# A change to a kernel

A Trainium2 kernel in raw Bass. Each change is traced through the code before it is run; then its result is given, and at the end why.

## The inputs

From the reference program:

~~~python
D_MODEL = 1024
BATCH = 1
SEQ = 512
DEPTH = 2
GROUP_WIDTH = 256
MIX_WIDTH = 4 * GROUP_WIDTH
Q_BLOCK = 128
EPS = 1e-6
D_FF = 2816
A_HEADS = 4
A_HEAD_DIM = 64
IDX_HEADS = 8
IDX_DIM = 32
TOPK_MAX = 256
REL_BUCKETS = 32
REL_MAX_DIST = 128
B_HEADS = 4
B_KEY_DIM = 32
B_VAL_DIM = 64
B_GATE_RANK = 16
B_GATE_TAU = 16.0
B_CHUNK = 64
C_CHANNELS = 256
C_KERNEL = 31
D_HEADS = 4
D_Q_RANK = 256
D_KV_RANK = 128
D_NOPE = 64
D_ROPE = 32
D_V = 64
D_QK = D_NOPE + D_ROPE
ROPE_THETA = 10000.0
IN_WIDTHS = (
    A_HEADS * A_HEAD_DIM, A_HEADS * A_HEAD_DIM, A_HEADS * A_HEAD_DIM,
    IDX_HEADS * IDX_DIM, IDX_DIM, IDX_HEADS,
    B_HEADS * B_KEY_DIM, B_HEADS * B_KEY_DIM, B_HEADS * B_VAL_DIM,
    B_GATE_RANK, B_HEADS * B_VAL_DIM,
    2 * C_CHANNELS,
    D_Q_RANK, D_KV_RANK, D_ROPE,
)
IN_WIDTH = sum(IN_WIDTHS)
N_EVEN = (DEPTH + 1) // 2
N_ODD = DEPTH // 2
HEAD_DIM = 64
ATT_HEADS = D_MODEL // (2 * HEAD_DIM)
ATT_WIDTH = ATT_HEADS * HEAD_DIM
ATT_BLOCK = 128
def setup_inputs(seed=0):
    out = dict(first_inputs(seed))
    for name, value in second_inputs(seed + 1).items():
        if name != "x":
            out[name + "_2"] = value
    return out
def setup_inputs(seed=0):
    import zlib
    import numpy as np
    out = dict(_drawn_inputs(seed))
    spreads = {}
    factors = {'a_q_norm': 6.361,
     'a_k_norm': 6.045,
     'd_qa_norm': 6.422,
     'd_kva_norm': 2.993,
     'd_q_norm': 6.984,
     'd_k_norm': 7.126,
     's5_a_re_2': 200.0,
     'rg_conv_b_2': 4.158,
     'rg_b_r_2': 64.0,
     'rg_b_i_2': 42.476,
     's5_a_im_2': 56.68,
     's5_log_dt_2': 60.368,
     's5_b_re_2': 64.0,
     's5_b_im_2': 64.0,
     's5_c_re_2': 64.0,
     's5_c_im_2': 64.0}
    for name, (base, spread) in spreads.items():
        noise = np.random.default_rng([zlib.crc32(name.encode()), seed]).standard_normal(out[name].shape)
        drawn = base * np.exp(spread * noise) if base else spread * noise
        out[name] = __import__('jax').numpy.asarray(drawn.astype(out[name].dtype))
    for name, factor in factors.items():
        out[name] = (out[name] * factor).astype(out[name].dtype)
    return out
~~~

## The kernel

This version passes the check below. Parts that the changes do not touch are left out, as marked.

~~~python
import math
from itertools import count
import numpy as np
import concourse.bass as bass
from concourse import mybir
from contextlib import ExitStack
F32 = mybir.dt.float32
F32R = mybir.dt.float32r
I32 = mybir.dt.int32
ALU = mybir.AluOpType
ACT = mybir.ActivationFunctionType
AX = mybir.AxisListType
P = 128
SEQ = 512
TB = SEQ // P
D = 1024
KD = D // P
FF = 2816
NF = FF // P
DEPTH = 2
# ... lines 21 to 25 left out
IDX_HEADS, IDX_DIM = 8, 32
B_HEADS, B_KEY, B_VAL, B_CHUNK, B_RANK = 4, 32, 64, 64, 16
NCH = SEQ // B_CHUNK
TAPS = 31
D_HEADS, D_NOPE, D_ROPE, D_V = 4, 64, 32, 64
D_QK = D_NOPE + D_ROPE
E_HEADS, E_DIM, E_ROPE = 8, 64, 16
# ... lines 33 to 38 left out
WCOL, _at = {}, 0
for _n, _c in _w.items():
    WCOL[_n] = _at
# ... lines 42 to 104 left out
for _n, _v in shape_constants().items():
# ... lines 106 to 121 left out
    return out, at
R1, NR1 = row_starts(ROWS1)
# ... lines 124 to 157 stand in the diff
E_SEQ = []
_bu = _yy = 0
for _b, (_n, _c) in enumerate(E_BLOCKS):
    for _c in range(2):
# ... lines 162 to 171 left out
while _yy < NST:
    if _bu < NST:
        E_SEQ.append(("bu", _bu))
        _bu += 1
    E_SEQ.append(("yy", _yy))
# ... lines 177 to 187 stand in the diff
class Stage:
    def __init__(self, before, loads, result, ffn):
        self.loads, self.result, self.is_ffn = loads, result, ffn
        self.units, self.splits, self.results, self.ffns, self.slots, self.in_turn = before
    def after(self):
        n = len(self.loads)
        return (self.units + n, self.splits + 1, self.results + self.result, self.ffns + self.is_ffn,
                [self.slots[q] + sum(self.loads[q::SLOTS]) for q in range(SLOTS)], n % SLOTS == 0)
    def loaded(self, n):
        q = n % SLOTS
        return 16 * (self.slots[q] + sum(self.loads[q:n + 1:SLOTS]))
# ... lines 199 to 209 stand in the diff
N_ROW_DMAS = len(ROWS1) + DEPTH * (len(LAYER_ROWS) + 3) + len(ROWS2) + 1 + 2
class Sem:
    def __init__(self, h, per, start):
        self.h, self.per, self.start = h, per, start
    def by(self, layer, k):
        return self.start + layer * self.per + k
# ... lines 216 to 218 left out
def program(nc, I, out):
    ctx = ExitStack()
    with ctx:
# ... lines 222 to 225 left out
        def over(name, shape, base, skip=0):
            return nc.alloc_sbuf_tensor_at(name, shape, F32R, offset=at[base] + skip)
        def sem(name, per=0, start=0):
            return Sem(ctx.enter_context(nc.semaphore(name)), per, start)
        x = sb("x", [P, KD, SEQ])
        xn = sb("xn", [P, KD, SEQ])
        y = xn
        wring = sb("wring", [P, 2, KD, 256])
# ... lines 234 to 243 left out
        hpad = sb("hpad", [P, 2, TAPS - 1 + SEQ])
        att_diag = sb("att_diag", [P, TB, B_HEADS, P])
        sb("xn_more", [P, 2, SEQ])
        small = sb("small", [P, 64])
# ... lines 248 to 258 stand in the diff
        gup = sb("gup", [B_RANK, P])
        pb = [ctx.enter_context(nc.psum_tensor(f"bank{i}", [P, SEQ], F32)) for i in range(8)]
        bias_dram = nc.dram_tensor("bias_by_distance", [A_HEADS, BIAS_N], F32, kind="Internal")
# ... lines 262 to 267 left out
        def T(n):
            return arena[:, n, :]
        def W(n):
            return scratch[:, n, :]
        ident = C("ident")
        SQ, RT = 22, 30
        sg = arena[:, 44:46, :]
# ... lines 275 to 281 stand in the diff
        t_hraw, t_hsq, t_hr, t_hn = [0, 1], [2, 36], [37, 39], [40, 41]
# ... lines 283 to 285 left out
        t_score = 33
# ... lines 287 to 293 stand in the diff
        def p_buf(units, u):
            return T(((11, 12, 21) if units is HYB_UNITS else (34, 35, 36))[u % 3])
# ... lines 296 to 334 left out
        norm_ps = sem("norm_ps", 3)
# ... lines 336 to 343 stand in the diff
        unit_ps = sem("unit_ps")
        xn_hi_ready = sem("xn_hi_ready")
        xn_lo_ready = sem("xn_lo_ready")
        sg_ready = sem("sg_ready", 0, 2)
        h_full = sem("h_full", 0, 2)
# ... lines 349 to 355 stand in the diff
        idx_acc = sem("idx_acc", NIDX)
        idx_mask = sem("idx_mask", 3)
        top_max = sem("top_max", 3 * TOPK // 8)
# ... lines 359 to 365 stand in the diff
        mn_ps = sem("mn_ps", 7)
# ... lines 367 to 474 left out
        def sp_free(sp, st, q, used):
            if used is not None:
                sp.e.wait_ge(w_used.h, used - 1 + q // 2)
            elif st.units:
                sp.e.wait_ge(unit_ps.h, st.free(q))
        def sp_ffn(sp, st, gate, up, down):
# ... lines 481 to 492 left out
            with sp.e.Fori(0, NF // SLOTS) as i:
                for q in range(SLOTS):
                    sp.e.wait_ge(unit_ps.h, u0 + SLOTS * i + (q + 1))
                    sp.e.dma_start(wunit[:, q, :].unsqueeze(1), d[:, bass.ds(SLOTS * i + q, 1), :]).then_inc(u_in[q].h, 16)
# ... lines 497 to 502 stand in the diff
                if n < SLOTS:
                    sp_free(sp, st, n, used)
                else:
                    sp.e.wait_ge(unit_ps.h, st.units + n - SLOTS + 1)
                sp.e.dma_start(wunit[:, n % SLOTS, :], d[:, k, :]).then_inc(u_in[n % SLOTS].h, 16)
        @block.sync
        def _(e):
            sp = Eng(e)
# ... lines 511 to 513 left out
            e.dma_start(relb[0:32, :], I["rel_bias"]).then_inc(relb_in.h, 16)
            for tb in range(TB):
                e.dma_start(arena[:, 2 * tb:2 * tb + 2, :],
                            I["x"][0, tb * P:(tb + 1) * P, :].rearrange("p (a c) -> p a c", a=2)).then_inc(token_dma.h, 16)
# ... lines 518 to 544 stand in the diff
            sp.e.wait_ge(unit_ps.h, STAGES["out", "even"].units)
            for q, n in enumerate(("s5_b_re_2", "s5_b_im_2")):
                e.dma_start(T(e_bst)[:, q * 256:(q + 1) * 256].rearrange("p (j c) -> p j c", c=SSM_C),
                            I[n][0].rearrange("(j q) p c -> (q p) j c", q=2)).then_inc(s5_in.h, 16)
            for q, n in enumerate(("s5_c_re_2", "s5_c_im_2")):
                cd = T(e_cst + q).rearrange("p (t d s) -> p t d s", t=4, d=2)
                src = I[n][0].rearrange("(t g) c s -> (g c) t s", t=4)
                for d in range(2):
                    e.dma_start(cd[:, :, d, :], src).then_inc(s5_in.h, 16)
            e.dma_start(T(e_pos).bitcast(I32), bass.AP(I["positions_2"].tensor, 0, [[0, P], [1, SEQ]])).then_inc(s5_in.h, 16)
# ... lines 555 to 561 stand in the diff
                    a = E_BLOCKS[b][1]
                    e.dma_start(wring[:, n % 2], win[:, :, a:a + 256]).then_inc(w_in_sem[n % 2].h, 16)
# ... lines 564 to 569 left out
            win = I["od_w_in_2"][0].rearrange("(k p) n -> p k n", p=P)
# ... lines 571 to 582 left out
            for tb in range(TB):
                sp.e.wait_ge(fin_sb.h, 2 * tb + 2)
                e.dma_start(out[0, tb * P:(tb + 1) * P, :].rearrange("p (a c) -> p a c", a=2),
                            arena[:, 2 * tb:2 * tb + 2, :]).then_inc(token_dma.h, 16)
            sp.e.wait_ge(token_dma.h, 2 * 16 * TB)
        def pe_norm(pe, n):
            for k in range(KD):
# ... lines 590 to 599 stand in the diff
            for m in range(KD):
                mm = split_product(down_bank(m), slot, m, hi, lo, False, stop)
# ... lines 602 to 604 left out
        def pe_ffn(pe, st):
# ... lines 606 to 635 left out
            with pe.e.Fori(0, NF // SLOTS - 1) as i:
                for q in range(SLOTS):
                    pe.e.wait_ge(u_lo.h, u0 + SLOTS * i + (SLOTS + q + 1))
                    pe.e.wait_ge(h_lo_ready.h, f * NF + SLOTS * i + (SLOTS + q + 1))
                    hi, lo = [t[:, bass.ds(SLOTS * i + (SLOTS + q), 1), :].rearrange("p a c -> p (a c)") for t in (h_hi, h_lo)]
# ... lines 641 to 645 left out
        def pe_out(pe, st, order, free):
            for n, k in enumerate(order):
                pe.e.wait_ge(u_lo.h, st.units + n + 1)
                pe.e.wait_ge(xn_lo_ready.h, st.splits * KD + n + 1)
                if n:
                    down_unit(n % SLOTS, xn_hi[:, k, :], xn_lo[:, k, :], n == KD - 1)
                else:
                    for m in (0, 2, 3, 4, 5, 6, 7, 1):
# ... lines 654 to 665 stand in the diff
                    if ni == 0:
                        pe.e.wait_ge(z_sb.h, z_sb.by(pe.l, Z_POS["ik"] + 1))
                    r = 32 * (h % 4)
                    N = (tb + 1) * P
# ... lines 670 to 711 stand in the diff
                if i >= 3:
                    pe.e.wait_ge(mn_ln.h, mn_ln.by(pe.l, i - 2))
                nc.tensor.matmul(pb[1 + i % 3][:, :], C("blk64"), T(t_zsq[i]), start=True, stop=True).then_inc(mn_ps.h, 1)
            pe.e.wait_ge(zsq.h, zsq.by(pe.l, 6))
            pe.e.wait_ge(mn_ln.h, mn_ln.by(pe.l, 2))
            nc.tensor.matmul(pb[2][:, :], C("mean256"), T(t_zsq[4]), start=True, stop=False)
            nc.tensor.matmul(pb[2][:, :], C("mean256"), T(t_zsq[5]), start=False, stop=True).then_inc(mn_ps.h, 1)
# ... lines 719 to 724 stand in the diff
                    tb = 2 * q + r
# ... lines 726 to 889 left out
                eng.e.wait_ge(ez_sb.h, len(E_Z))
# ... lines 891 to 897 stand in the diff
                    _, b, c, n, i = t
                    s = b % 2
                    bank = pb[nz % 2]
# ... lines 901 to 1003 left out
        def _(e):
# ... lines 1005 to 1028 left out
            for h in range(A_HEADS):
                nc.tensor.matmul(pb[h][:, :], C("flip"), arena[:, 8 + h, :], start=True, stop=True).then_inc(pro_ps.h, 1)
            pe.e.wait_ge(pro_sb.h, 4 + 2 + A_HEADS)
            for l in range(DEPTH):
                pe.l = l
# ... lines 1034 to 1040 stand in the diff
                pe_norm(pe, l * 3 + 2)
                pe_ffn(pe, STAGES["ffn2", l])
            pe.l = DEPTH
# ... lines 1044 to 1069 left out
        def act_norm(act, n, st=None):
            nc.scalar.preload_act_table_set(LN_EXP)
            for k in range(KD):
                act.e.wait_ge(x_ready.h, n * KD + (k + 1))
                nc.scalar.activation(T(SQ + k), x[:, k, :], ACT.Square).then_inc(sq_done.h, 1)
            if st:
                for q in range(2):
                    act.e.wait_ge(u_in[q].h, st.loaded(q))
                    split_unit(q)
            act.e.wait_ge(norm_ps.h, n + 1)
            nc.scalar.activation(T(RT), pb[6][:, :], ACT.Ln, bias=C("eps")).then_inc(norm_ln.h, 1)
            act.e.wait_ge(norm_ln.h, n + 1)
            nc.scalar.activation(T(RT), T(RT), ACT.Exp, scale=-0.5).then_inc(norm_r.h, 1)
            if st:
# ... lines 1084 to 1090 stand in the diff
            f = st.ffns
            with act.e.Fori(0, NF // 2) as i:
# ... lines 1093 to 1106 left out
            with act.e.Fori(0, NF // SLOTS) as i:
                for q in range(SLOTS):
                    s = (q + 2) % SLOTS
                    act.e.wait_ge(u_in[s].h, st.loaded(2 * NF + 2 + q) + 16 * i)
                    split_unit(s)
        def rstd(act, src, dst, ln, r, k):
# ... lines 1113 to 1123 stand in the diff
                    _, tb, h = t
                    N = (tb + 1) * P
# ... lines 1126 to 1155 stand in the diff
            act.e.wait_ge(cur_ready.h, cur_ready.by(act.l, 4))
            gb = cur[:, RL["b_gate_bias"]:RL["b_gate_bias"] + 1]
            nc.scalar.activation(W(w_mn), pb[0][:, :], ACT.Identity, bias=gb).then_inc(g_abs.h, 1)
            nc.scalar.activation(T(t_ab), pb[0][:, :], ACT.Abs, bias=gb).then_inc(g_abs.h, 1)
            act.e.wait_ge(g_abs.h, g_abs.by(act.l, 2))
            nc.scalar.activation(T(t_ab), T(t_ab), ACT.Exp, scale=-1.0).then_inc(g_abs.h, 1)
            act.e.wait_ge(g_abs.h, g_abs.by(act.l, 3))
            nc.scalar.activation(T(t_ab), T(t_ab), ACT.Ln, bias=1.0).then_inc(g_abs.h, 1)
            bank = [1, 2, 3, 1, 2, 3]
# ... lines 1165 to 1234 left out
        def act_units(act, st, a, b):
            for n in range(a, b):
                act.e.wait_ge(u_in[n % SLOTS].h, st.loaded(n))
                split_unit(n % SLOTS)
# ... lines 1239 to 1246 left out
        def act_even(act):
# ... lines 1248 to 1251 left out
            act.e.wait_ge(par.h, 6)
            nc.scalar.activation(c_sin, c_fr, ACT.Sin, scale=TWO_PI).then_inc(par_act.h, 1)
# ... lines 1254 to 1260 stand in the diff
                    act.e.wait_ge(s5_p.h, j - 2)
                    act.e.wait_ge(s5_q.h, j - 2)
                act.e.wait_ge(s5_frac.h, j + 1)
                nc.scalar.activation(s5_sin[j % 3], s5_d[j % 2], ACT.Sin, scale=TWO_PI).then_inc(s5_trig.h, 1)
                act.e.wait_ge(s5_quart.h, j + 1)
                nc.scalar.activation(s5_cos[j % 3], s5_d2[j % 2], ACT.Sin, scale=TWO_PI).then_inc(s5_trig.h, 1)
            for t in E_SEQ:
                if t[0] == "z":
                    _, b, c, n, i = t
# ... lines 1270 to 1275 left out
                    bank = pb[nz % 2]
# ... lines 1277 to 1280 left out
                    else:
                        dst = T(dict(u=e_u, q=e_q, k=e_k)[n] + i)
                        nc.scalar.activation(dst, bank[:, :], ACT.Copy,
                                             scale=float(E_DIM ** -0.5) if n == "q" else 1.0).then_inc(ez_sb.h, 1)
# ... lines 1285 to 1351 left out
        def _(e):
# ... lines 1353 to 1381 left out
            for i, (dst, n) in enumerate(((col1, NR1), (col2, NR2), (col3, NR3), (s5col, 3 * NST))):
                dst = dst[:, 0:3, :].rearrange("p a c -> p (a c)") if dst is s5col else dst[:, :]
# ... lines 1384 to 1394 left out
            for h in range(A_HEADS):
                act.e.wait_ge(pro_ps.h, KD + 4 + 2 + h + 1)
                nc.scalar.activation(bias[:, h, :], pb[h][:, :], ACT.Copy).then_inc(pro_sb.h, 1)
            for l in range(DEPTH):
# ... lines 1399 to 1406 stand in the diff
                act_ffn(act, STAGES["ffn2", l])
            act.l = DEPTH
            n = 3 * DEPTH
# ... lines 1410 to 1425 left out
        def dve_norm(dve, n, g, st=None):
            if st:
                for q in range(2):
                    dve.e.wait_ge(u_hi.h, st.units + q + 1)
                    split_rest(q)
            dve.e.wait_ge(norm_r.h, n + 1)
            for k in range(KD):
                nc.vector.scalar_tensor_tensor(out=xn[:, k, :], in0=x[:, k, :], scalar=g(k), in1=T(RT),
                                               op0=ALU.mult, op1=ALU.mult).then_inc(xn_ready.h, 1)
                if st and k >= 1:
                    split_chunk(dve, st, k - 1, k - 1)
            if st:
# ... lines 1438 to 1444 stand in the diff
                                    w_hi[:, slot, :, :].rearrange("p k c -> p (k c)").bitcast(F32),
                                    ALU.subtract).then_inc(u_lo.h, 1)
        def dve_ffn(dve, st, take):
            f = st.ffns
            with dve.e.Fori(0, NF // 2) as i:
                for c in range(2):
# ... lines 1451 to 1458 left out
                    hi, lo = [t[:, bass.ds(2 * i + c, 1), :].rearrange("p a c -> p (a c)") for t in (h_hi, h_lo)]
# ... lines 1460 to 1481 left out
        def dve_index(dve):
            ni = nt = 0
            for tb in (3, 2, 1):
                N = (tb + 1) * P
# ... lines 1486 to 1492 stand in the diff
                        dve.e.wait_ge(idx_acc.h, idx_acc.by(dve.l, ni))
                        ins = nc.vector.scalar_tensor_tensor(out=score(tb), in0=r, scalar=w, in1=score(tb),
# ... lines 1495 to 1510 left out
        def dve_conv(dve):
            dve.e.wait_ge(hp_ready.h, hp_ready.by(dve.l, 2))
            for n in range(2 * TAPS):
                j, ct = n // 2, n % 2
# ... lines 1515 to 1880 left out
        def _(e):
# ... lines 1882 to 1893 left out
            for l in range(DEPTH):
# ... lines 1895 to 1898 left out
                for n, s in (("a_q_norm", A_DIM ** -0.5), ("d_q_norm", D_QK ** -0.5)):
                    c = cur[:, RL[n]:RL[n] + 1]
                    nc.vector.tensor_scalar(c, c, float(s), None, ALU.mult).then_inc(cur_ready.h, 1)
                def gain(name):
# ... lines 1903 to 1909 stand in the diff
                dve_attention(dve, HYB_UNITS, STAGES["out", l], Y_HYB)
                dve_take(dve, STAGES["out", l], add)
                dve_norm(dve, l * 3 + 2, gain("ffn2_norm"), STAGES["ffn2", l])
# ... lines 1913 to 1927 left out
            dve_take(dve, STAGES["out", "odd"], to_r)
            dve_post(dve, 2, gain2("norm_mix_post_2", 1))
# ... lines 1930 to 1939 stand in the diff
            pool.e.wait_ge(g_exp.h, g_exp.by(pool.l, 5))
            for h in range(B_HEADS):
                nc.gpsimd.tensor_scalar(kdm[h], W(w_e1n), C("headcol")[:, h:h + 1], None, ALU.mult).then_inc(b_kd.h, 1)
            for u in range(8):
                dst = T((t_dq + t_dk)[u])[0:D_QK, :]
# ... lines 1945 to 1952 left out
        def pool_attention(pool, units):
            U = len(units)
            for i in range(U + 1):
                for u in ([0, 1, 2] if i == 0 else [i + 2]):
                    if u in BM and units is HYB_UNITS:
                        _, h, tb = units[u]
# ... lines 1959 to 2016 left out
                tt(y[:, 4 + c, :], T(e_u + c), T(e_glu + c), ALU.mult).then_inc(y_ssm.h, 1)
# ... lines 2018 to 2028 stand in the diff
                tt(T(o_i + k), T(o_i + k), T(o_xc + k), ALU.mult).then_inc(o_gx.h, 1)
# ... lines 2030 to 2036 left out
        def _(e):
# ... lines 2038 to 2040 left out
            for l in range(DEPTH):
                pool.l = l
                pool.e.wait_ge(cur_ready.h, cur_ready.by(pool.l, 4))
# ... lines 2044 to 2049 stand in the diff
            pool_even(pool)
            pool_attention(pool, E_UNITS)
# ... lines 2052 to 2059 left out
def kernel(**inputs):
# ... lines 2061 to 2066 left out
    I = {n[3:]: nc.dram_tensor(n, a.shape, mybir.dt.from_np(a.dtype), kind="ExternalInput").ap()
# ... lines 2068 to 2072 left out
~~~

## The check

Each version is built for the chip and then run in the instruction-level simulator with its race detector on. The run must end, and the outputs must be finite and agree with the reference within bounds. A version can fail by a data race, a semaphore race, a deadlock, NaN or inf, wrong values, a read of memory that it has not written, or a refusal by the build. The simulator fills memory that was never written with NaN and refuses most reads of bytes that still belong to an earlier tile. The race detector takes semaphore waits and drains, with what follows from them, as order. Queue order serves between TensorE's matmuls and transposes, except in the row-tile case below; on another engine it does not order a compute instruction's write after an earlier compute instruction's read, whatever the distance. It also counts as data races, when nothing orders them, two engines on one PSUM bank and 32-partition quadrant, reads included; two matmuls from different row tiles of one tiling mode into one bank and quadrant; and two Pool instructions in which different Q7 cores both read or both write the same 16 partitions, the cores being counted from each operand's start partition. A wait on an engine's compute instruction covers its earlier compute instructions. Most reads of SBUF or PSUM bytes last written under another tensor's name are refused, padding included.

## Change 1, to the kernel above

~~~diff
--- before.py
+++ after.py
@@ -124,34 +124,27 @@
 RL, NRL = row_starts(LAYER_ROWS)
 R2, NR2 = row_starts([("layers", DEPTH * NRL)] + ROWS2)
 NR3 = DEPTH * TAPS * 2
-Z_BLOCKS = [
-    [("iq0", 0, "feat"), ("iq1", 128, "feat")],
-    [("ik", 0, "feat"), ("iw", 128, "iw"), ("bg", 136, "bg")],
-    [("aq0", 0, "feat"), ("aq1", 128, "feat")],
-    [("ak0", 0, "feat"), ("ak1", 128, "feat")],
-    [("br0", 0, "feat"), ("br1", 128, "feat")],
-    [("cg0", 0, "feat"), ("cg1", 128, "feat")],
-    [("ca0", 0, "feat"), ("ca1", 128, "feat")],
-    [("dcq0", 0, "feat"), ("dcq1", 128, "feat")],
-    [("dckv", 0, "feat"), ("dkpe", 128, "kpe")],
-    [("bq", 0, "feat"), ("bk", 128, "feat")],
-    [("bv01", 0, "tok"), ("bv23", 1, "tok")],
-    [("av01", 0, "tok"), ("av23", 1, "tok")],
-]
-Z_SRC = [("iq", 256), None, ("aq", 256), ("ak", 256), ("br", 256), ("cg", 256), ("ca", 256), ("dcq", 256),
-         ("dckv", 160), ("bq", 256), ("bv", 256), ("av", 256)]
+Z_LABELS = ["iq0", "iq1", "ik", "misc", "aq0", "aq1", "ak0", "ak1", "br0", "br1", "cg0", "cg1", "ca0", "ca1", "dcq0", "dcq1",
+            "dckv", "bq", "bk"]
+Z_TOK = KD // 2
+NZU = len(Z_LABELS) + Z_TOK
+MISC = [(0, "bg", B_RANK), (B_RANK, "bg", B_RANK), (32, "iw", IDX_HEADS), (40, "dkpe", 24), (64, "dkpe", D_ROPE)]
+MISC_W = 64 + D_ROPE
+Z_LOADS = [{"ik": P // IDX_DIM, "misc": len(MISC)}.get(_x, 1) for _x in Z_LABELS] + [2] * Z_TOK
 IDX_UNITS = [(tb, h) for tb in (3, 2, 1) for h in range(IDX_HEADS)]
 Z_SEQ = []
 _left = list(IDX_UNITS)
-for _b, _chunks in enumerate(Z_BLOCKS):
-    for _c, (_label, _col, _kind) in enumerate(_chunks):
-        Z_SEQ.append(("z", _b, _c, _label, _col, _kind, _c == len(_chunks) - 1))
-        if _b >= 2:
-            for _ in range(2):
-                if _left:
-                    Z_SEQ.append(("idx",) + _left.pop(0))
+for _u, _label in enumerate(Z_LABELS):
+    Z_SEQ.append(("z", _u, _label))
+    if _label == "aq0":
+        Z_SEQ.append(("iw",))
+    if _u >= 4:
+        for _ in range(2):
+            if _left:
+                Z_SEQ.append(("idx",) + _left.pop(0))
+Z_SEQ.append(("tok",))
 assert not _left
-Z_POS = {t[3]: n for n, t in enumerate(Z_SEQ) if t[0] == "z"}
+Z_POS = {t[2]: n for n, t in enumerate(Z_SEQ) if t[0] == "z"}
 NZ = len(Z_SEQ)
 NIDX = len(IDX_UNITS)
 E_BLOCKS = [("u", 1536), ("u", 1792), ("q", 0), ("q", 256), ("k", 512), ("k", 768), ("v", 1024), ("v", 1280)]
@@ -177,11 +170,8 @@
     _yy += 1
 E_Z = [t for t in E_SEQ if t[0] == "z"]
 MAGIC = float(1.5 * 2 ** 23)
-U_Z = [6 if s is None else 1 for s in Z_SRC]
-USE_EVEN = DEPTH * len(U_Z)
-USE_ODD = USE_EVEN + len(E_BLOCKS) + 2
-DMA_EVEN = [DEPTH * sum(U_Z[_s::2]) for _s in range(2)]
-DMA_ODD = [DMA_EVEN[_s] + (len(E_BLOCKS) + 2) // 2 for _s in range(2)]
+USE_ODD = len(E_BLOCKS) + 2
+DMA_ODD = [USE_ODD // 2] * 2
 SLOTS = 4
 UNITS = 3 * NF
 assert NF % 2 == 0 and (2 * NF) % SLOTS == 0 and KD == 8
@@ -199,11 +189,13 @@
     def free(self, q):
         return self.units - SLOTS + 1 + q if self.in_turn else self.units
 STAGES, _before = {}, (0, 0, 0, 0, [0] * SLOTS, False)
-for _n in [(_k, _l) for _l in range(DEPTH) for _k in ("ffn1", "out", "ffn2")] + [
+for _n in [(_k, _l) for _l in range(DEPTH) for _k in ("ffn1", "in", "out", "ffn2")] + [
         ("out", "even"), ("ffn", "even"), ("in", "odd"), ("out", "odd"), ("ffn", "odd")]:
     _ffn = _n[0].startswith("ffn")
-    STAGES[_n] = Stage(_before, [1] * (UNITS if _ffn else 2 * KD if _n[0] == "in" else KD), _n[0] != "in", _ffn)
+    _loads = Z_LOADS if _n[0] == "in" and _n[1] != "odd" else [1] * (UNITS if _ffn else 2 * KD if _n[0] == "in" else KD)
+    STAGES[_n] = Stage(_before, _loads, _n[0] != "in", _ffn)
     _before = STAGES[_n].after()
+Z_STAGES = [STAGES["in", _l] for _l in range(DEPTH)]
 Y_HYB, Y_EVEN, Y_ODD = [2, 3, 4, 5, 6, 7, 0, 1], [4, 5, 6, 7, 0, 1, 2, 3], list(range(KD))
 X1 = (1 + 3 * DEPTH) * KD
 IDX_POS = [n for n, t in enumerate(Z_SEQ) if t[0] == "idx"]
@@ -248,11 +240,13 @@
         arena = sb("arena", [P, 46, SEQ])
         w_uq = arena[:, 43:45, 0:384]
         w_ukv = arena[:, 45, :]
+        Z_HI = 36
         wunit = wring[:, :, :, :].rearrange("p s k c -> p (s k c)").rearrange("p (u c) -> p u c", u=SLOTS)
         w_lo = over("w_lo", [P, SLOTS, KD, P], "wring")
         w_hi = over("w_hi", [P, SLOTS, KD, P], "scratch")
         xn_lo = over("xn_lo", [P, KD, SEQ], "xn")
         xn_hi = over("xn_hi", [P, KD, SEQ], "hpad")
+        z_hi = over("z_hi", [P, KD, SEQ], "arena", Z_HI * SEQ * 4)
         h_hi = over("h_hi", [P, NF, SEQ], "arena")
         h_lo = over("h_lo", [P, NF, SEQ], "arena", NF * SEQ * 4)
         H_LO = NF
@@ -275,7 +269,7 @@
         t_iq, t_ik, t_aq, t_ak, t_av = [0, 1], 2, [3, 4], [5, 6], 7
         t_bq, t_bk, t_bv, t_br, t_ca, t_cg = 9, 10, 11, [13, 14], [15, 16], [17, 18]
         t_dcq, t_dckv, t_kpe, t_dv, t_dq, t_dk = [19, 20], 21, 22, 23, [25, 26, 27, 28], [29, 30, 31, 32]
-        t_gl = 38
+        t_gl, t_iw = 24, 45
         t_zsq = [25, 26, 27, 28, 29, 30, 31]
         t_zr = [32, 36, 37, 39, 40, 41]
         t_hc, t_csq, t_cr = [15, 16], [17, 18], 19
@@ -287,7 +281,7 @@
         sc_at = {3: 0, 2: 512, 1: 896}
         scores = arena[:, 33:36, :].rearrange("p t c -> p (t c)")
         w_mn, w_la, w_e1, w_e1n, w_e2 = 9, 10, 4, 5, 6
-        idx_r = [0, 1, 2, 3]
+        idx_r = [W(8), W(9), W(10), T(44)]
         kdm = [W(7), W(8), W(9), W(10)]
         def Sst(c):
             return scratch[:, (c - 1) // 2, ((c - 1) % 2) * 256:((c - 1) % 2) * 256 + 256]
@@ -336,8 +330,8 @@
         norm_ln = sem("norm_ln", 3)
         norm_r = sem("norm_r", 3)
         xn_ready = sem("xn_ready", 24)
-        w_in_sem = [sem("w_loaded0", 16 * sum(U_Z[0::2])), sem("w_loaded1", 16 * sum(U_Z[1::2]))]
-        w_used = sem("w_used", len(U_Z))
+        w_in_sem = [sem("w_loaded0"), sem("w_loaded1")]
+        w_used = sem("w_used")
         u_in = [sem(f"u_loaded{q}") for q in range(SLOTS)]
         u_hi = sem("u_hi")
         u_lo = sem("u_lo")
@@ -349,7 +343,7 @@
         h_hi_ready = sem("h_hi_ready")
         h_lo_ready = sem("h_lo_ready")
         down_ps = sem("down_ps")
-        z_ps = sem("z_ps", sum(len(b) - 1 for b in Z_BLOCKS))
+        z_ps = sem("z_ps", 1)
         idx_ps = sem("idx_ps", NIDX)
         z_sb = sem("z_sb", NZ)
         zsq = sem("zsq", 7)
@@ -359,7 +353,8 @@
         top_rep = sem("top_rep", 3 * TOPK // 8)
         top_done = sem("top_done", 3)
         cur_ready = sem("cur_ready", 4)
-        smallw_in = sem("smallw_in", 16 * 3)
+        smallw_in = sem("smallw_in", 16 * 2)
+        gup_in = sem("gup_in", 16)
         hp_ready = sem("hp_ready", 2)
         conv = sem("conv", TAPS * 2)
         conv_sq = sem("conv_sq", 2)
@@ -497,6 +492,31 @@
             for k in range(NF // SLOTS * SLOTS, NF):
                 sp.e.wait_ge(unit_ps.h, u0 + k + 1)
                 sp.e.dma_start(wunit[:, k % SLOTS, :], d[:, k, :]).then_inc(u_in[k % SLOTS].h, 16)
+        def sp_z(sp, st, win):
+            for n in range(NZU):
+                if n < SLOTS:
+                    sp_free(sp, st, n, None)
+                else:
+                    sp.e.wait_ge(unit_ps.h, st.units + n - SLOTS + 1)
+                u, loaded = wunit[:, n % SLOTS, :], u_in[n % SLOTS].h
+                tiles = u.rearrange("p (k c) -> p k c", k=KD)
+                label = Z_LABELS[n] if n < len(Z_LABELS) else "tok"
+                if label == "tok":
+                    k = 2 * (n - len(Z_LABELS))
+                    for q, name in enumerate(("bv", "av")):
+                        sp.e.dma_start(u.rearrange("p (k c) -> p k c", k=2)[:, :, q * 256:(q + 1) * 256],
+                                       win[:, k:k + 2, WCOL[name]:WCOL[name] + 256]).then_inc(loaded, 16)
+                elif label == "ik":
+                    for r in range(P // IDX_DIM):
+                        sp.e.dma_start(tiles[:, :, r * IDX_DIM:(r + 1) * IDX_DIM],
+                                       win[:, :, WCOL["ik"]:WCOL["ik"] + IDX_DIM]).then_inc(loaded, 16)
+                elif label == "misc":
+                    for c, name, w in MISC:
+                        sp.e.dma_start(tiles[:, :, c:c + w], win[:, :, WCOL[name]:WCOL[name] + w]).then_inc(loaded, 16)
+                else:
+                    name, c = (label[:-1], int(label[-1])) if label[-1] in "01" else (label, 0)
+                    a = WCOL[name] + c * P
+                    sp.e.dma_start(tiles, win[:, :, a:a + P]).then_inc(loaded, 16)
         def sp_out(sp, st, used, w, order):
             d = w.rearrange("(j p) n -> p j n", p=P)
             for n, k in enumerate(order):
@@ -518,27 +538,13 @@
             for l in range(DEPTH):
                 sp.l = l
                 sp_ffn(sp, STAGES["ffn1", l], I["ffn1_gate"][l], I["ffn1_up"][l], I["ffn1_down"][l])
+                e.dma_start(gup[:, :], I["b_gate_up"][l]).then_inc(gup_in.h, 16)
+                sp_z(sp, STAGES["in", l], I["w_in"][l].rearrange("(k p) n -> p k n", p=P))
                 sp.e.wait_ge(unit_ps.h, STAGES["out", l].units)
+                sp.e.wait_ge(idx_acc.h, idx_acc.by(sp.l, NIDX))
                 e.dma_start(w_uq, I["d_uq"][l].rearrange("(k p) n -> p k n", p=P)).then_inc(smallw_in.h, 16)
                 e.dma_start(w_ukv, I["d_ukv"][l]).then_inc(smallw_in.h, 16)
-                e.dma_start(gup[:, :], I["b_gate_up"][l]).then_inc(smallw_in.h, 16)
-                win = I["w_in"][l].rearrange("(k p) n -> p k n", p=P)
-                for b, src in enumerate(Z_SRC):
-                    s = b % 2
-                    if b >= 2:
-                        sp.e.wait_ge(w_used.h, w_used.by(sp.l, b - 1))
-                    if src:
-                        a, n = WCOL[src[0]], src[1]
-                        e.dma_start(wring[:, s, :, 0:n], win[:, :, a:a + n]).then_inc(w_in_sem[s].h, 16)
-                    else:
-                        for r in range(4):
-                            e.dma_start(wring[:, s, :, r * IDX_DIM:(r + 1) * IDX_DIM],
-                                        win[:, :, WCOL["ik"]:WCOL["ik"] + IDX_DIM]).then_inc(w_in_sem[s].h, 16)
-                        e.dma_start(wring[:, s, :, 128:136],
-                                    win[:, :, WCOL["iw"]:WCOL["iw"] + IDX_HEADS]).then_inc(w_in_sem[s].h, 16)
-                        e.dma_start(wring[:, s, :, 136:152],
-                                    win[:, :, WCOL["bg"]:WCOL["bg"] + B_RANK]).then_inc(w_in_sem[s].h, 16)
-                sp_out(sp, STAGES["out", l], (l + 1) * len(U_Z), I["w_out"][l], Y_HYB)
+                sp_out(sp, STAGES["out", l], None, I["w_out"][l], Y_HYB)
                 sp_ffn(sp, STAGES["ffn2", l], I["ffn2_gate"][l], I["ffn2_up"][l],
                        I["ffn2_down"][l])
             sp.l = DEPTH
@@ -555,7 +561,7 @@
             win = I["ev_w_in_2"][0].rearrange("(k p) n -> p k n", p=P)
             glu = I["s5_w_glu_2"][0].rearrange("(k p) n -> p k n", p=P)
             for b in range(len(E_BLOCKS) + 2):
-                n = USE_EVEN + b
+                n = b
                 if b >= 2:
                     sp.e.wait_ge(w_used.h, n - 1)
                 if b < len(E_BLOCKS):
@@ -590,10 +596,10 @@
                 pe.e.wait_ge(sq_done.h, n * KD + (k + 1))
                 mm = nc.tensor.matmul(pb[6][:, :], C("mean1024"), T(SQ + k), start=(k == 0), stop=(k == KD - 1))
             mm.then_inc(norm_ps.h, 1)
-        def split_product(ps, slot, t, hi, lo, start, stop):
-            nc.tensor.matmul(ps, w_hi[:, slot, t, :], hi, start=start, stop=False)
-            nc.tensor.matmul(ps, w_lo[:, slot, t, :], hi, start=False, stop=False)
-            return nc.tensor.matmul(ps, w_hi[:, slot, t, :], lo, start=False, stop=stop)
+        def split_product(ps, slot, t, hi, lo, start, stop, M=P):
+            nc.tensor.matmul(ps, w_hi[:, slot, t, 0:M], hi, start=start, stop=False)
+            nc.tensor.matmul(ps, w_lo[:, slot, t, 0:M], hi, start=False, stop=False)
+            return nc.tensor.matmul(ps, w_hi[:, slot, t, 0:M], lo, start=False, stop=stop)
         def down_bank(m):
             return pb[(m + 6) % 8][:, :]
         def down_unit(slot, hi, lo, stop):
@@ -654,12 +660,11 @@
                         free(pe, m)
                         mm = split_product(down_bank(m), 0, m, xn_hi[:, k, :], xn_lo[:, k, :], True, False)
                     mm.then_inc(unit_ps.h, 1)
-        def pe_z(pe, norms):
-            used = [0, 0]
-            nz = ni = 0
+        def pe_z(pe, st):
+            ni = 0
             for n, t in enumerate(Z_SEQ):
                 bank = pb[n % 4]
-                if n >= 4:
+                if n >= 4 and t[0] != "tok":
                     pe.e.wait_ge(z_sb.h, z_sb.by(pe.l, n - 3))
                 if t[0] == "idx":
                     _, tb, h = t
@@ -670,42 +675,39 @@
                     nc.tensor.matmul(bank[:, 0:N], T(t_iq[h // 4])[r:r + 32, tb * P:(tb + 1) * P],
                                      T(t_ik)[r:r + 32, 0:N], start=True, stop=True).then_inc(idx_ps.h, 1)
                     ni += 1
-                    continue
-                _, b, c, label, col, kind, last = t
-                s = b % 2
-                if c == 0:
-                    used[s] += U_Z[b]
-                    pe.e.wait_ge(w_in_sem[s].h, w_in_sem[s].by(pe.l, 16 * used[s]))
-                w = wring[:, s, :, :]
-                if kind == "feat":
+                elif t[0] == "iw":
+                    pe.e.wait_ge(z_sb.h, z_sb.by(pe.l, Z_POS["misc"] + 1))
+                    r = slice(32, 32 + IDX_HEADS)
+                    for tb in range(TB):
+                        mm = nc.tensor.transpose(bank[:, 8 * tb:8 * tb + 8], T(t_iw)[r, tb * P:(tb + 1) * P], ident[r, r])
+                    mm.then_inc(z_ps.h, 1)
+                elif t[0] == "z":
+                    _, u, label = t
+                    M = MISC_W if label == "misc" else P
+                    pe.e.wait_ge(u_lo.h, st.units + u + 1)
                     for k in range(KD):
-                        if n == 0:
-                            pe.e.wait_ge(xn_ready.h, norms * KD + k + 1)
-                        mm = nc.tensor.matmul(bank[:, :], w[:, k, col:col + P], xn[:, k, :],
-                                              start=(k == 0), stop=(k == KD - 1))
-                elif kind == "bg":
-                    for k in range(KD):
-                        mm = nc.tensor.matmul(bank[0:B_RANK, :], w[:, k, col:col + B_RANK], xn[:, k, :],
-                                              start=(k == 0), stop=(k == KD - 1))
-                elif kind == "kpe":
-                    for k in range(KD):
-                        mm = nc.tensor.matmul(bank[64:96, :], w[:, k, col:col + D_ROPE], xn[:, k, :],
-                                              start=(k == 0), stop=(k == KD - 1))
-                elif kind == "iw":
-                    for tb in range(TB):
-                        for k in range(KD):
-                            mm = nc.tensor.matmul(bank[:, 8 * tb:8 * tb + 8], xn[:, k, tb * P:(tb + 1) * P],
-                                                  w[:, k, col:col + IDX_HEADS], start=(k == 0), stop=(k == KD - 1))
+                        if u == 0:
+                            pe.e.wait_ge(xn_lo_ready.h, st.splits * KD + k + 1)
+                        mm = split_product(bank[0:M, :], u % SLOTS, k, z_hi[:, k, :], xn_lo[:, k, :], k == 0, k == KD - 1, M)
+                    mm.then_inc(unit_ps.h, 1)
                 else:
-                    for q in range(2):
-                        tb = 2 * col + q
-                        for k in range(KD):
-                            mm = nc.tensor.matmul(bank[:, q * 256:(q + 1) * 256], xn[:, k, tb * P:(tb + 1) * P],
-                                                  w[:, k, :], start=(k == 0), stop=(k == KD - 1))
-                mm.then_inc((w_used if last else z_ps).h, 1)
+                    for q in range(Z_TOK):
+                        u = len(Z_LABELS) + q
+                        pe.e.wait_ge(u_lo.h, st.units + u + 1)
+                        wh, wl = [w[:, u % SLOTS, :, :].rearrange("p k c -> p (k c)").rearrange("p (k c) -> p k c", k=2)
+                                  for w in (w_hi, w_lo)]
+                        for r in range(2):
+                            k = 2 * q + r
+                            for tb in range(TB):
+                                cols = slice(tb * P, (tb + 1) * P)
+                                o = pb[4 + tb][:, :]
+                                nc.tensor.matmul(o, z_hi[:, k, cols], wh[:, r, :], start=(k == 0), stop=False)
+                                nc.tensor.matmul(o, z_hi[:, k, cols], wl[:, r, :], start=False, stop=False)
+                                mm = nc.tensor.matmul(o, xn_lo[:, k, cols], wh[:, r, :], start=False, stop=(k == KD - 1))
+                        mm.then_inc(unit_ps.h, 1)
         def pe_mixers(pe):
-            pe.e.wait_ge(z_sb.h, z_sb.by(pe.l, NZ))
-            pe.e.wait_ge(smallw_in.h, smallw_in.by(pe.l, 16 * 3))
+            pe.e.wait_ge(z_sb.h, z_sb.by(pe.l, NZ - 1))
+            pe.e.wait_ge(gup_in.h, gup_in.by(pe.l, 16))
             nc.tensor.matmul(pb[0][:, :], gup[:, :], T(t_gl)[0:B_RANK, :], start=True, stop=True).then_inc(gate_log_ps.h, 1)
             for i in range(4):
                 pe.e.wait_ge(zsq.h, zsq.by(pe.l, i + 1))
@@ -719,6 +721,8 @@
             pe.e.wait_ge(zsq.h, zsq.by(pe.l, 7))
             pe.e.wait_ge(mn_ln.h, mn_ln.by(pe.l, 3))
             nc.tensor.matmul(pb[3][:, :], C("mean128"), T(t_zsq[6]), start=True, stop=True).then_inc(mn_ps.h, 1)
+            pe.e.wait_ge(z_sb.h, z_sb.by(pe.l, NZ))
+            pe.e.wait_ge(smallw_in.h, smallw_in.by(pe.l, 16 * 2))
             pe.e.wait_ge(mn_x.h, mn_x.by(pe.l, 7))
             for q in range(2):
                 for r in range(2):
@@ -891,7 +895,7 @@
         EVEN = dict(qk=even_qk, mask=lambda m, h, tb, u: (C("lnmult")[:, SEQ - (tb + 1) * P:], 0),
                     v=lambda m, h, b: e_vv[:, b, h * E_DIM:(h + 1) * E_DIM], ready=even_ready)
         def pe_even(pe, norms):
-            inc = list(DMA_EVEN)
+            inc = [0, 0]
             nz = 0
             for t in E_SEQ:
                 if t[0] == "z":
@@ -1034,7 +1038,7 @@
                 pe_norm(pe, l * 3)
                 pe_ffn(pe, STAGES["ffn1", l])
                 pe_norm(pe, l * 3 + 1)
-                pe_z(pe, l * 3 + 1)
+                pe_z(pe, STAGES["in", l])
                 pe_mixers(pe)
                 pe_attention(pe, HYB_UNITS, HYB)
                 pe_out(pe, STAGES["out", l], Y_HYB, att_free)
@@ -1084,7 +1088,9 @@
                 nc.scalar.preload_act_table(ACT.Silu)
                 for k in range(KD):
                     act.e.wait_ge(xn_ready.h, n * KD + k + 1)
-                    nc.scalar.activation(xn_hi[:, k, :], xn[:, k, :], ACT.Copy).then_inc(xn_hi_ready.h, 1)
+                    nc.scalar.activation(chunk_hi(st, k), xn[:, k, :], ACT.Copy).then_inc(xn_hi_ready.h, 1)
+        def chunk_hi(st, k):
+            return (z_hi if st in Z_STAGES else xn_hi)[:, k, :]
         def split_unit(slot):
             nc.scalar.activation(w_hi[:, slot, :, :].rearrange("p k c -> p (k c)"), wunit[:, slot, :], ACT.Copy).then_inc(u_hi.h, 1)
         def act_ffn(act, st):
@@ -1113,11 +1119,11 @@
             nc.scalar.activation(dst, src, ACT.Ln, bias=C("eps")[0:dst.shape[0], :]).then_inc(ln.h, 1)
             act.e.wait_ge(ln.h, ln.by(act.l, k))
             nc.scalar.activation(dst, dst, ACT.Exp, scale=-0.5).then_inc(r.h, 1)
-        def act_z(act):
-            ni = nps = 0
-            nused = 0
-            dst = dict(iq0=0, iq1=1, ik=2, aq0=3, aq1=4, ak0=5, ak1=6, av01=7, av23=8, bq=9, bk=10, bv01=11, bv23=12,
-                       br0=13, br1=14, ca0=15, ca1=16, cg0=17, cg1=18, dcq0=19, dcq1=20, dckv=21)
+        def act_z(act, st):
+            ni = 0
+            dst = dict(iq0=0, iq1=1, ik=2, aq0=3, aq1=4, ak0=5, ak1=6, bq=9, bk=10, br0=13, br1=14, ca0=15, ca1=16, cg0=17,
+                       cg1=18, dcq0=19, dcq1=20, dckv=21)
+            act_units(act, st, 2, 3)
             for n, t in enumerate(Z_SEQ):
                 bank = pb[n % 4]
                 if t[0] == "idx":
@@ -1126,30 +1132,37 @@
                     act.e.wait_ge(idx_ps.h, idx_ps.by(act.l, ni + 1))
                     if ni >= 4:
                         act.e.wait_ge(idx_acc.h, idx_acc.by(act.l, ni - 3))
-                    nc.scalar.activation(W(idx_r[ni % 4])[:, 0:N], bank[:, 0:N], ACT.Relu).then_inc(z_sb.h, 1)
+                    nc.scalar.activation(idx_r[ni % 4][:, 0:N], bank[:, 0:N], ACT.Relu).then_inc(z_sb.h, 1)
                     ni += 1
-                    continue
-                _, b, c, label, col, kind, last = t
-                if last:
-                    nused += 1
-                    act.e.wait_ge(w_used.h, w_used.by(act.l, nused))
-                else:
-                    nps += 1
-                    act.e.wait_ge(z_ps.h, z_ps.by(act.l, nps))
-                if label in ("aq0", "aq1", "ak0", "ak1", "dcq0", "dcq1", "dckv"):
-                    q = ("aq0", "aq1", "ak0", "ak1", "dcq0", "dcq1", "dckv").index(label)
-                    nc.scalar.activation(T(t_zsq[q]), bank[:, :], ACT.Square).then_inc(zsq.h, 1)
-                if kind == "iw":
+                elif t[0] == "iw":
+                    act.e.wait_ge(z_ps.h, z_ps.by(act.l, 1))
                     nc.scalar.activation(wA, bank[:, 0:32], ACT.Copy,
                                          scale=float((IDX_DIM * IDX_HEADS) ** -0.5)).then_inc(z_sb.h, 1)
-                elif kind == "bg":
-                    nc.scalar.activation(T(t_gl)[0:B_RANK, :], bank[0:B_RANK, :], ACT.Copy).then_inc(z_sb.h, 1)
-                elif kind == "kpe":
-                    nc.scalar.activation(T(t_kpe)[64:96, :], bank[64:96, :], ACT.Copy).then_inc(z_sb.h, 1)
+                elif t[0] == "z":
+                    _, u, label = t
+                    act.e.wait_ge(unit_ps.h, st.units + u + 1)
+                    if label in ("aq0", "aq1", "ak0", "ak1", "dcq0", "dcq1", "dckv"):
+                        q = ("aq0", "aq1", "ak0", "ak1", "dcq0", "dcq1", "dckv").index(label)
+                        nc.scalar.activation(T(t_zsq[q]), bank[:, :], ACT.Square).then_inc(zsq.h, 1)
+                    if label == "misc":
+                        r = slice(32, 32 + IDX_HEADS)
+                        nc.scalar.activation(T(t_gl)[0:B_RANK, :], bank[0:B_RANK, :], ACT.Copy)
+                        nc.scalar.activation(T(t_iw)[r, :], bank[r, :], ACT.Copy)
+                        nc.scalar.activation(T(t_kpe)[64:96, :], bank[64:96, :], ACT.Copy).then_inc(z_sb.h, 1)
+                    else:
+                        f = {"br": ACT.Silu, "cg": ACT.Sigmoid}.get(label[:2], ACT.Copy)
+                        scale = float(B_KEY ** -0.5) if label == "bq" else 1.0
+                        nc.scalar.activation(T(dst[label]), bank[:, :], f, scale=scale).then_inc(z_sb.h, 1)
+                    act_units(act, st, u + 3, u + 4)
                 else:
-                    f = {"br": ACT.Silu, "cg": ACT.Sigmoid}.get(label[:2], ACT.Copy)
-                    s = float(B_KEY ** -0.5) if label == "bq" else 1.0
-                    nc.scalar.activation(T(dst[label]), bank[:, :], f, scale=s).then_inc(z_sb.h, 1)
+                    act_units(act, st, NZU - 1, NZU)
+                    act.e.wait_ge(unit_ps.h, st.units + NZU)
+                    bv, av = [arena[:, v:v + 2, :].rearrange("p t c -> p (t c)").rearrange("p (b c) -> p b c", b=TB)
+                              for v in (t_bv, t_av)]
+                    for tb in range(TB):
+                        nc.scalar.activation(bv[:, tb, :], pb[4 + tb][:, 0:256], ACT.Copy)
+                        ins = nc.scalar.activation(av[:, tb, :], pb[4 + tb][:, 256:512], ACT.Copy)
+                    ins.then_inc(z_sb.h, 1)
         def act_mixers(act):
             nc.scalar.preload_act_table_set(LN_EXP)
             act.e.wait_ge(gate_log_ps.h, gate_log_ps.by(act.l, 1))
@@ -1254,7 +1267,7 @@
             act.e.wait_ge(par.h, 8)
             nc.scalar.activation(c_cos, c_f2, ACT.Sin, scale=TWO_PI).then_inc(par_act.h, 1)
             nz = j = ny = 0
-            nu = USE_EVEN
+            nu = 0
             nps = 0
             def trig(j):
                 if j >= 3:
@@ -1399,8 +1412,8 @@
                 act.l = l
                 act_norm(act, l * 3, STAGES["ffn1", l])
                 act_ffn(act, STAGES["ffn1", l])
-                act_norm(act, l * 3 + 1)
-                act_z(act)
+                act_norm(act, l * 3 + 1, STAGES["in", l])
+                act_z(act, STAGES["in", l])
                 act_mixers(act)
                 act_attention(act, HYB_UNITS, lambda p: (6, 7, 0, 1)[p], STAGES["out", l], Y_HYB, hyb_mixed)
                 act_norm(act, l * 3 + 2, STAGES["ffn2", l])
@@ -1438,7 +1451,7 @@
                 split_chunk(dve, st, KD - 1, KD - 1)
         def split_chunk(dve, st, n, k):
             dve.e.wait_ge(xn_hi_ready.h, st.splits * KD + n + 1)
-            nc.vector.tensor_tensor(xn_lo[:, k, :], xn[:, k, :], xn_hi[:, k, :].bitcast(F32),
+            nc.vector.tensor_tensor(xn_lo[:, k, :], xn[:, k, :], chunk_hi(st, k).bitcast(F32),
                                     ALU.subtract).then_inc(xn_lo_ready.h, 1)
         def split_rest(slot):
             nc.vector.tensor_tensor(w_lo[:, slot, :, :].rearrange("p k c -> p (k c)"), wunit[:, slot, :],
@@ -1486,7 +1499,7 @@
                 for h in range(IDX_HEADS):
                     dve.e.wait_ge(z_sb.h, z_sb.by(dve.l, IDX_POS[ni] + 1))
                     w = wA[:, tb * 8 + h:tb * 8 + h + 1]
-                    r = W(idx_r[ni % 4])[:, 0:N]
+                    r = idx_r[ni % 4][:, 0:N]
                     if h == 0:
                         ins = nc.vector.tensor_scalar(score(tb), r, w, None, ALU.mult)
                     else:
@@ -1903,7 +1916,7 @@
                     return lambda k: col1[:, bass.ds(l * KD + (R1[name] + k), 1)]
                 dve_norm(dve, l * 3, gain("ffn1_norm"), STAGES["ffn1", l])
                 dve_ffn(dve, STAGES["ffn1", l], add_half)
-                dve_norm(dve, l * 3 + 1, gain("mix_norm"))
+                dve_norm(dve, l * 3 + 1, gain("mix_norm"), STAGES["in", l])
                 dve_index(dve)
                 dve_conv(dve)
                 dve_mixers(dve)
@@ -1930,10 +1943,22 @@
             dve_norm(dve, n + 3, gain2("norm_ffn_pre_2", 1), STAGES["ffn", "odd"])
             dve_ffn(dve, STAGES["ffn", "odd"], to_r)
             dve_post(dve, 3, gain2("norm_ffn_post_2", 1))
+        def pool_units(pool, st, a, b):
+            for n in range(a, b):
+                q = n % SLOTS
+                pool.e.wait_ge(u_hi.h, st.units + n + 1)
+                nc.gpsimd.tensor_tensor(w_lo[:, q, :, :].rearrange("p k c -> p (k c)"), wunit[:, q, :],
+                                        w_hi[:, q, :, :].rearrange("p k c -> p (k c)").bitcast(F32),
+                                        ALU.subtract).then_inc(u_lo.h, 1)
+        def pool_z(pool, st):
+            for n in range(2, NZU):
+                pool_units(pool, st, n, n + 1)
+                for ct in range(2):
+                    if n == Z_LABELS.index(f"ca{ct}") + 3:
+                        pool.e.wait_ge(z_sb.h, z_sb.by(pool.l, max(Z_POS[f"ca{ct}"], Z_POS[f"cg{ct}"]) + 1))
+                        nc.gpsimd.tensor_tensor(hpad[:, ct, TAPS - 1:], T(t_ca[ct]), T(t_cg[ct]),
+                                                ALU.mult).then_inc(hp_ready.h, 1)
         def pool_mixers(pool):
-            for ct in range(2):
-                pool.e.wait_ge(z_sb.h, z_sb.by(pool.l, max(Z_POS[f"ca{ct}"], Z_POS[f"cg{ct}"]) + 1))
-                nc.gpsimd.tensor_tensor(hpad[:, ct, TAPS - 1:], T(t_ca[ct]), T(t_cg[ct]), ALU.mult).then_inc(hp_ready.h, 1)
             pool.e.wait_ge(g_exp.h, g_exp.by(pool.l, 3))
             nc.gpsimd.tensor_tensor(W(w_e1n), W(w_e1n), T(t_bk), ALU.mult).then_inc(b_kd.h, 1)
             pool.e.wait_ge(b_kd.h, b_kd.by(pool.l, 1))
@@ -2018,11 +2043,7 @@
         def pool_odd(pool):
             tt = nc.gpsimd.tensor_tensor
             st = STAGES["in", "odd"]
-            for n in range(2, 2 * KD):
-                pool.e.wait_ge(u_hi.h, st.units + n + 1)
-                q = n % SLOTS
-                tt(w_lo[:, q, :, :].rearrange("p k c -> p (k c)"), wunit[:, q, :],
-                   w_hi[:, q, :, :].rearrange("p k c -> p (k c)").bitcast(F32), ALU.subtract).then_inc(u_lo.h, 1)
+            pool_units(pool, st, 2, 2 * KD)
             for k in range(KD):
                 pool.e.wait_ge(og_sb.h, KD + k + 1)
                 pool.e.wait_ge(cv.h, LRU_TAPS * (k + 1))
@@ -2044,6 +2065,7 @@
                 pool.e.wait_ge(unit_ps.h, STAGES["ffn1", l].units + 2 * NF)
                 nc.gpsimd.memset(hpad[:, :, 0:TAPS - 1], 0.0)
                 nc.gpsimd.memset(att_diag[:, :, :, :], 0.0).then_inc(zeros_set.h, 1)
+                pool_z(pool, STAGES["in", l])
                 pool_mixers(pool)
                 pool_attention(pool, HYB_UNITS)
             pool.l = DEPTH
~~~

### Trace

1. Hunks in order.
 - Z tables: `Z_BLOCKS` becomes 19 labelled 128-column units plus 4 token units, so `NZU` = 23; `MISC` and `Z_LOADS` are new.
 - `USE_*`/`DMA_*`: the hybrid layers leave the old ring counts.
 - `STAGES`: adds ("in", l).
 - `z_hi`: laid over arena tiles 36..43.
 - Buffers: `t_gl` 38→24, `t_iw` = 45, `idx_r` becomes W(8), W(9), W(10), T(44).
 - Semaphores: `w_in_sem`, `w_used`, `z_ps`, `smallw_in`, new `gup_in`.
 - SP: `sp_z`; gup is loaded early; uq/ukv wait on `idx_acc`.
 - PE: `split_product` takes M; `pe_z` is rewritten with token products in banks 4..7; the `pe_mixers` waits move.
 - `pe_even`/`act_even`: the ring counts start at 0.
 - ACT: `chunk_hi`, `act_z`.
 - DVE: `chunk_hi`, `idx_r`, `st` passed to the second norm.
 - Pool: `pool_units`, `pool_z`; the hpad products move.

2. Sequence and counts.
 `Z_SEQ` runs 0 iq0, 1 iq1, 2 ik, 3 misc, 4 aq0, 5 iw, 6 and 7 idx, 8 aq1, and so on. Units u = 4..15 emit 2 idx each, which makes 24, so `assert not _left` holds. NZ = 19 + 1 + 24 + 1 = 45.
 `z_ps` is incremented once per layer, by iw, matching `sem("z_ps", 1)`. `smallw_in` gets 2 DMAs and `gup_in` gets 1, matching their per-layer counts.
 `Z_LOADS` gives ik 4, misc 5 and each token unit 2; `sp_z` issues 4, 5 and 2.
 23 % 4 = 3, so `in_turn` is False and the next stage's `free` waits for every unit. The counts close.

3. Unit flow.
 Unit n ≥ 4 is loaded after `unit_ps` ≥ units + n - 3, so unit n - 4 is consumed. ACT splits units 0 and 1 in `act_norm`, unit 2 before the loop, and unit u + 3 after evacuating unit u. The last loop trip, u = 18, splits unit 21; the token step then splits unit 22.
 Pool does the low parts for 2..22, and DVE does 0 and 1. PE waits `u_lo` ≥ units + u + 1.
 Pool's hpad product for ca1 sits after unit 16 (13 + 3). It needs z_sb of ca1 (u = 13), while ACT splits unit 16 right after evacuating u = 13. No cycle appears.
 PE's idx steps need ACT's evacuations, and ACT's `idx_acc` wait needs DVE, which needs earlier z_sb values only. No deadlock is found in the printed lines.

4. `z_hi` and its neighbours.
 It covers tiles 36..43, which ffn1's h_lo (22..43) held. ACT writes it after `xn_ready`, which follows the norm, itself after ffn1's results.
 Its last reader is PE's token step. `w_uq` (43, 44) is loaded after `unit_ps` reaches the out stage's count, so those reads are done. T(44), read by DVE, is covered by `idx_acc` at NIDX. `t_iw` (45) is read by the transposes before later units. These close.

5. PSUM.
 The token step uses banks 4..7. Bank 6 held the norm sum, read by ACT before `norm_ln`; PE's later `xn_lo_ready` wait follows from it.
 `pe_mixers` uses banks 0..3 before waiting for z_sb NZ. `NZ - 1` covers bk, the last user among banks 0..3. This closes.

6. Operands of misc.
 PE takes `w_hi[:, slot, t, 0:96]`, and `MISC` fills columns 0-16, 16-32, 32-40, 40-64 and 64-96 of every 128-column tile. All 96 columns PE reads are fresh. ACT's outputs at partitions 0, 32 and 64 fit the loaded columns.
 The transposes read partitions 32..39 against `ident[r, r]`. The rule tying their output dtype to the bank's is not visible in these lines.

7. Does anything read columns 96..127 of the misc unit?
 ACT runs `split_unit(3)`: `nc.scalar.activation(w_hi[:, slot, :, :]..., wunit[:, slot, :], ACT.Copy)`. It reads all 1024 elements of slot 3, including columns 96..127 of each of the 8 tiles. Pool's subtraction reads the same 1024.
 `sp_z` for misc writes only `tiles[:, :, c:c + w]`, ending at `MISC_W` = 96. So 8 × 32 elements per partition keep what was there.

8. Who wrote those bytes last?
 `wunit` is a view of `wring`, 2·8·256 = 4096 elements. `w_lo = over("w_lo", [P, SLOTS, KD, P], "wring")` is a separate tensor of 4·8·128 = 4096 elements at the same offset with skip 0. Slot 3 is elements 3072..4095 in both, so the low part is written in place.
 In layer 0, ffn1 has 66 units, and the last in slot 3 is unit 63. Its order is: DMA into wring, ACT reads wunit, then the low part is written under `w_lo` (`split_rest` writes `w_lo[:, slot, :, :]`, all 1024 elements). PE reads `w_lo`.
 The mixer stage reloads slot 3 first with unit 3, which is misc (n % 4 = 3). Columns 96..127 therefore still carry `w_lo`'s name when ACT reads them through `wring`. The check refuses that, "padding included".
 Every other unit fills its slot: plain units 8 × 128, ik 4 × 32 columns, token units 2 × 512. The old ring read only the columns it loaded (0:152 of its mixed block), so this read is new.
 It happens on every schedule, when ACT runs `act_units(act, st, 3, 4)` after iq0 in layer 0.

9. `idx_r` against the mixers.
 The last idx unit, 23, waits `idx_acc` ≥ 20, which proves units 0..19 consumed. Unit 21 lies in W(9). `w_mn` = 9, and `act_mixers` writes `W(w_mn)` after waiting only for `gate_log_ps` and `cur_ready`.
 Is DVE's read of unit 21 ordered before that write? PE's gate matmul waits z_sb NZ-1 (ACT) and `gup_in`, which is loaded before `sp_z`. Unit 2 onwards gets its low part from Pool, and SP waits on `unit_ps`. The wait on `idx_acc` NIDX reaches PE only through `smallw_in`, after the gate matmul.
 The printed `cur_ready` increments precede the norms. Nothing printed orders the two, so an unordered write after a read is also present. It is met later than step 8, since the misc split comes near the start of the stage.

10. Remaining hunks.
 The even block starts its ring counts at 0, and the hybrid layers do not use `w_used` now; their `sp_out` call passes None, so `sp_free` takes the `unit_ps` branch. The `pool_odd` loop is only refactored.

11. Weighing.
 Two faults stand. The first met, certain on every schedule, is the misc unit's full-slot split reading 32 columns per tile that its loads never write and whose bytes last belonged to `w_lo`. The unordered reuse of W(9) comes later in the same layer. The forecast is a refused read of another tensor's bytes.

Verdict before the run: it reads memory that it has not written, or goes out of bounds (chance of passing: 4 in 100).

### Result

The version read memory that it had not written, or went out of bounds.

~~~text
RuntimeError: Attempt to read data for sbuf tensor wring (id: 8) accessed memory that's potentially conflicting with
  - w_lo_49 (line 219, 
~~~

## Trying a fix

Steps 7 and 8 found this fault: `wring` (id: 8) is the tensor under `wunit`, `w_lo_49` is the low part laid over it, and line 219 likely lies in `program`; the message is cut after it. Step 9's unordered reuse of W(9) is mended too.

~~~diff
--- before.py
+++ after.py
@@ -129,5 +129,6 @@
 Z_TOK = KD // 2
 NZU = len(Z_LABELS) + Z_TOK
-MISC = [(0, "bg", B_RANK), (B_RANK, "bg", B_RANK), (32, "iw", IDX_HEADS), (40, "dkpe", 24), (64, "dkpe", D_ROPE)]
+MISC = [(0, "bg", B_RANK), (B_RANK, "bg", B_RANK), (32, "iw", IDX_HEADS), (40, "dkpe", 24), (64, "dkpe", D_ROPE),
+        (64 + D_ROPE, "dkpe", D_ROPE)]
 MISC_W = 64 + D_ROPE
 Z_LOADS = [{"ik": P // IDX_DIM, "misc": len(MISC)}.get(_x, 1) for _x in Z_LABELS] + [2] * Z_TOK
@@ -1169,4 +1170,5 @@
             act.e.wait_ge(cur_ready.h, cur_ready.by(act.l, 4))
             gb = cur[:, RL["b_gate_bias"]:RL["b_gate_bias"] + 1]
+            act.e.wait_ge(idx_acc.h, idx_acc.by(act.l, NIDX))
             nc.scalar.activation(W(w_mn), pb[0][:, :], ACT.Identity, bias=gb).then_inc(g_abs.h, 1)
             nc.scalar.activation(T(t_ab), pb[0][:, :], ACT.Abs, bias=gb).then_inc(g_abs.h, 1)
~~~

The sixth load fills columns 96 to 127 of all eight tiles, and both `Z_LOADS` and `sp_z` take the count from `MISC`; `MISC_W` stays 96. The new wait adds no cycle: idx unit 23 already needed 20 accumulations, and the last four need only z_sb values that ACT has given. Left-out lines of the mixers may still hide a race or a stale tile. Chance of passing: 72 in 100.

The patched version passed the check.

The pass confirms that the load at `64 + D_ROPE` ends the refused read. It does not test the `idx_acc` wait alone, and the patched version was not run on a chip. The patch cures the refused read: the bytes that the split reads are now written by the unit's own loads, though those columns enter no product. It costs one more DMA per layer and gives up the overlap of ACT's gate chain with the last index accumulations; for `w_mn` alone a count of 22 would do. Narrowing both ACT's split and Pool's subtraction to the `MISC_W` loaded columns of each misc tile was another way.

## Why change 1 failed

The deciding rule is the check's: most reads of bytes last written under another tensor's name are refused, padding included. Before the change the hybrid layers read from the ring only the columns they had loaded, and `w_mn` shared no tile with `idx_r`.

On a chip the stale columns would be finite leftovers, and `w_hi[:, slot, t, 0:M]` with M = 96 keeps them out of every product, so for this fault only the checker objects.

The trace in hindsight. The forecast was right, by the right cause. Steps 7 and 8 decided it, and they hold.

Step 9's second fault, the last reads of `idx_r` against ACT's write of `W(w_mn)`, was mended in the same try by the wait for `idx_acc` at NIDX. No run shows that race itself, and none tests the wait apart from the load.

Step 6 left the dtype of the transposes' output open. The patched version keeps those lines and passes, so that doubt closes for the check.

To carry over. When a partly filled weight tile moves into a ring slot that a full-slot split reads, and the slot is also written under an overlaid name, count the columns the loads write against the columns the split reads, not those the matmul uses.
